# A change to a kernel

A Trainium2 kernel in raw Bass. Each change is traced through the code before it is run; then its result is given, and at the end why.

## The inputs

From the reference program:

~~~python
D_MODEL = 1024
BATCH = 1
SEQ = 512
DEPTH = 2
CHUNK = 64
N_A_LAYERS = DEPTH // 2
N_B_LAYERS = DEPTH - N_A_LAYERS
RWKV_HEAD = 64
RWKV_HEADS = D_MODEL // RWKV_HEAD
DECAY_LORA = 64
A_LORA = 64
GATE_LORA = 160
LNX_EPS = 64e-5
DA_HEAD_DIM = 64
DA_HEADS = D_MODEL // (2 * DA_HEAD_DIM)
DA_V_DIM = 2 * DA_HEAD_DIM
ROPE_DIM = DA_HEAD_DIM // 4
ROPE_THETA = 500000.0
Q_BLOCK = 128
SUBLN_EPS = 1e-5
D_FF = ((8 * D_MODEL + 3 * 256 - 1) // (3 * 256)) * 256
NORM_EPS = 1e-6
MIX_WIDTH = D_MODEL
BRANCH = MIX_WIDTH // 2
GLA_HEADS = 4
GLA_DK = BRANCH // 2 // GLA_HEADS
GLA_DV = BRANCH // GLA_HEADS
GLA_RANK = 16
GLA_TAU = 16.0
GLA_CHUNK = 64
SGU_GROUPS = 4
SGU_CHUNK = 128
SGU_CH = BRANCH // SGU_GROUPS
RET_HEADS = 4
RET_DK = BRANCH // 2 // RET_HEADS
RET_DV = BRANCH // RET_HEADS
RET_CHUNK = 128
ROPE_BASE = 10000.0
POOL_WINDOWS = (2, 4, 8, 16)
POOL_CH = BRANCH // len(POOL_WINDOWS)
DN_ALPHA = (2 * DEPTH) ** 0.25
DN_BETA = (8 * DEPTH) ** -0.25
LN_EPS = 1e-5
def setup_inputs(seed=0):
    out = dict(first_inputs(seed))
    for name, value in second_inputs(seed + 1).items():
        if name != "x":
            out[name + "_2"] = value
    return out
def setup_inputs(seed=0):
    import zlib
    import numpy as np
    out = dict(_drawn_inputs(seed))
    spreads = {}
    factors = {'rw_w1': 3.249,
     'rw_w2': 3.244,
     'rw_lnx_w': 3.751,
     'kv_g': 3.315,
     'k_norm_g': 5.156,
     'da_q_norm_g': 4.976,
     'da_lam_q2': 3.169,
     'da_subln_g': 5.336,
     'l0_b_a_2': 8.0,
     'l0_gla_norm_g_2': 3.67,
     'l0_sgu_ln_g_2': 8.0,
     'l0_sgu_ln_b_2': 31.238,
     'l0_b_s_2': 3.28,
     'l1_ret_norm_g_2': 3.806,
     'l1_pool_scale_2': 8.0,
     'l1_ln_b_2': 2.806}
    for name, (base, spread) in spreads.items():
        noise = np.random.default_rng([zlib.crc32(name.encode()), seed]).standard_normal(out[name].shape)
        drawn = base * np.exp(spread * noise) if base else spread * noise
        out[name] = __import__('jax').numpy.asarray(drawn.astype(out[name].dtype))
    for name, factor in factors.items():
        out[name] = (out[name] * factor).astype(out[name].dtype)
    return out
~~~

## The kernel

This version passes the check below. Parts that the changes do not touch are left out, as marked.

~~~python
from contextlib import ExitStack
import numpy as np
import concourse.bass as bass
from concourse import mybir
F32 = mybir.dt.float32
F32R = mybir.dt.float32r
BF16 = mybir.dt.bfloat16
I32 = mybir.dt.int32
ALU = mybir.AluOpType
ACT = mybir.ActivationFunctionType
AX = mybir.AxisListType
P = 128
S = 512
D = 1024
KT = D // P
# ... lines 16 to 19 left out
CH = 64
# ... lines 21 to 29 left out
CORE_MASKS = ("incl", "strict", "four_t", "four_n", "eye", "lv2", "lv3", "lv4", "lv5")
CST_PARTS = ("ident", "ones", "blkmean", "allmean", "sel64", "sel128", "rot1", "rot2", "incl", "causal", "blk")
# ... lines 32 to 37 left out
def host_constants():
# ... lines 39 to 44 left out
    put("ident", np.eye(P))
# ... lines 46 to 67 left out
    put("incl", same & up)
# ... lines 69 to 193 left out
        self.before = {}
        self.user = {}
    def add(self, key, banks, eng):
        banks = (banks,) if isinstance(banks, int) else tuple(banks)
        self.n[eng] += 1
        self.info[key] = (banks, eng, len(self.order), self.n[eng])
        self.before[key] = [self.user[b] for b in banks if b in self.user]
        for b in banks:
            self.user[b] = ("job", key)
        self.order.append(key)
# ... lines 204 to 228 left out
          42: (("rrb", 0), ("rrb", 1)), 43: (("rrb", 2), ("rrb", 3))}
for _t in range(TT):
    for _at, _what in ((3, ("ks", _t + 1)), (4, ("gu", 2 * _t)), (5, ("gu", 2 * _t + 1)), (6, ("go", 2 * _t)),
                       (7, ("go", 2 * _t + 1))):
        if _what != ("ks", TT):
            EVEN_AT[5 * _t + _at] = (_what,)
    for _at, _what in ((10, ("ks", _t + 1)), (11, ("ru", _t)), (13, ("ro", _t))):
        if _what != ("ks", TT):
            ODD_AT[5 * _t + _at] = (_what,)
    EVEN_AT[23 + _t] = (("smean", _t),)
    EVEN_AT[27 + _t] = (("sq", _t),)
    ODD_AT[29 + _t] = (("rmean", _t),)
    ODD_AT[33 + _t] = (("pool", _t), ("sq", _t))
UNITS = ((0, 0), (1, 1), (0, 1), (1, 0))
NLV = 5
def tt_half(lv, q, r):
# ... lines 245 to 256 stand in the diff
            mine[f"{kind}{lv}"] = [(kind, tt, lv, 0), (kind, tt, lv, 1)]
# ... lines 258 to 264 stand in the diff
            out += [("bt", tt)]
        elif name in chain and tt:
            out += chain[name]
        elif name in mine and t:
            out += mine[name]
    return out
def make_jobs():
    j = Jobs()
    for k in range(KT):
        j.add(("xt", k), 4 + k % 2, "A")
    j.add(("rms", 0), 6, "A")
    j.add(("pv",), 7, "A")
    for n in ("a1", "w1", "a2", "w2", "k", "r", "g1", "v"):
        j.step(n)
    j.add(("ksq",), 4, "A")
    for k in range(KT):
        j.add(("kinv", k), 6 + k % 2, "D")
    low, high, third, fourth = (0, 1), (2, 3), (4, 5), (6, 7)
    for tt in range(TT + 1):
        for what, n, *lv in core_slots(tt):
            if what == "B" and n == KT:
                j.add(("bonus",), 5, "A")
            elif what == "AtX":
                j.add(("AtX", n), low, "D")
            elif what == "An":
                j.add(("An", n), high, "D")
            elif what == "At":
                j.add(("At", n), fourth, "D")
            elif what == "G":
                j.add(("G", n, *lv), high if lv[1] else low, "D")
# ... lines 295 to 303 stand in the diff
                j.add(("X", n), 4, "D")
            elif what == "U":
                j.add(("U", n), fourth, "A")
            elif what == "YS":
                j.add(("S", n), 4, "D")
                j.add(("Y", n), 5, "A")
    for k in range(KT):
        j.add(("gmean", k), 6 + k % 2, "D")
    j.add(("gvar",), 5, "A")
    for k in range(KT):
        j.add(("grstd", k), 4, "D")
        j.add(("vT", k), 5, "D")
        j.add(("bb", k), 6, "A")
        if k % 2:
            s = PL.first["g2"] + k // 2
            pr = (2 * (s % 2), 2 * (s % 2) + 1)
            j.before[("step", s)] = [j.user[b] for b in pr if b in j.user]
# ... lines 321 to 366 left out
        for what, i in EVEN_AT.get(n, ()):
# ... lines 368 to 389 left out
        for what, i in ODD_AT.get(n, ()):
# ... lines 391 to 427 left out
def build(nc, t, out):
    JB = make_jobs()
    ctx = ExitStack()
    with ctx:
# ... lines 432 to 434 left out
        def size(shape, dt):
            n = 2 if dt == BF16 else 4
            for s in shape[1:]:
                n *= s
            return (n + 31) // 32 * 32
        def at(name, shape, dt, offset):
            assert offset + size(shape, dt) <= end, (name, offset + size(shape, dt) - end)
            return nc.alloc_sbuf_tensor_at(name, shape, dt, offset=offset)
        def sb(name, shape, dt=F32):
            r = at(name, shape, dt, top[0])
            top[0] += size(shape, dt)
# ... lines 446 to 464 left out
        X_lo = sb("X_lo", [P, KT, S], F32R)
        arena = top[0]
        def here(offset):
            spot = [offset]
            def alloc(name, shape, dt=F32):
                r = at(name, shape, dt, spot[0])
                spot[0] += size(shape, dt)
                return r
            alloc.spot = spot
            return alloc
        a_ = here(arena)
        xtok = a_("xtok", [P, TT, D])
        prow = [a_("prow0", [P, P]), a_("prow1", [NROWS_B, P])]
        heads_f = a_("heads_f", [16, D])
        lamr = a_("lamr", [1, 256])
        lamp = a_("lamp", [1, 128])
# ... lines 481 to 490 stand in the diff
        kn_lo = here(sgf_at)("kn_lo", [16, S], F32R)
        kn_hi = here(sgf_at + size([P, S], F32))("kn_hi", [16, S], F32R)
        keep = a_("keep", [P, S])
        pchunk = a_("pchunk", [P, KT, NCH])
        mid_hi = a_("mid_hi", [P, S], F32R)
        mid_lo = a_("mid_lo", [P, S], F32R)
        midf_at = a_.spot[0]
        midf = a_("midf", [P, S])
        lvl = here(midf_at)("lvl", [P, len(CORE_MASKS), CH])
        xs = here(midf_at + size([P, len(CORE_MASKS), CH], F32))("xs", [P, KT, CH])
        Ti = here(midf_at - 2 * size([P, S], F32))("Ti", [P, 2, 2, 4, CH])
        b_ = here(midf_at - 2 * size([P, S], F32))
        grow = [b_("grow0", [P, S]), b_("grow1", [P, S])]
        mixk = [rt, here(midf_at + size([P, len(CORE_MASKS), CH], F32))("mixk", [P, S])]
        b_ = here(x_at + size([P, KT, S], F32))
        btok = b_("btok", [P, D])
        ktok = b_("ktok", [P, D])
        state = [b_(f"state{i}", [P, KT, CH]) for i in range(2)]
        us = b_("us", [P, 2, KT, CH])
        b_ = here(w_at)
        TT2 = [b_(f"TT{i}", [P, 2, 2, 2, 4, CH]) for i in range(2)]
        Gs = b_("Gs", [P, 2, KT, CH])
        Rb = b_("Rb", [P, 2, KT, CH])
        Rk = b_("Rk", [P, 2, KT, CH])
        AV = b_("AV", [P, 2, KT, CH])
        b_ = here(raw_at)
        At = b_("At", [P, 2, KT, CH])
        Lm = [b_(f"Lm{i}", [P, 2, KT, CH]) for i in range(2)]
        Ak = b_("Ak", [P, 2, KT, CH])
        b_ = here(arena + size([P, KT, S + 1], F32))
        sg_hi = b_("sg_hi", [P, 2, S], F32R)
        sg_lo = b_("sg_lo", [P, 2, S], F32R)
        gn_hi = b_("gn_hi", [16, S], F32R)
# ... lines 524 to 530 stand in the diff
        hb_lo = a_("hb_lo", [P, FT, S], F32R)
        sgate = a_("sgate", [P, 2, S])
        a_ = here(arena)
        ak = a_("ak", [P, KT, S])
        aq = a_("aq", [P, KT, S])
        av = a_("av", [P, TT, D])
        oT = a_("oT", [P, KT, S])
        rope = a_("rope", [P, 2, S])
        Pb = a_("Pb", [P, 6, S])
        PTs = a_("PTs", [P, 2, S])
        tq2 = a_("tq2", [P, 2, S])
        rth = a_("rth", [16, S])
        n_hi = a_("n_hi", [16, S], F32R)
        n_lo = a_("n_lo", [16, S], F32R)
        a_ = here(arena)
        mix = a_("mix", [P, KT, S])
        eqk = a_("eqk", [P, 4, S])
# ... lines 548 to 553 left out
        svt = here(a_.spot[0])("svt", [P, 2, S])
# ... lines 555 to 563 left out
        even_end = a_.spot[0]
        b_ = here((end - 5 * size([P, S], F32)) // 32 * 32)
        kt2 = b_("kt2", [P, 2, 256])
        posi = here(b_.spot[0])("posi", [P, S], I32)
        sT = b_("sT", [P, 2, S])
        est = [b_(f"est{i}", [P, 4, P]) for i in range(2)]
        assert even_end <= (end - 5 * size([P, S], F32)) // 32 * 32, (even_end - end) / 2048
        a_ = here(arena)
# ... lines 572 to 578 left out
        csn = here(a_.spot[0])("csn", [P, 2, S])
# ... lines 580 to 587 left out
        assert a_.spot[0] <= (end - 5 * size([P, S], F32)) // 32 * 32, (a_.spot[0] - end) / 2048
        a_ = here(arena)
        ost = a_("ost", [P, TT, D])
        psum = ctx.enter_context(nc.psum_tensor("psum", [P, 8, S], F32))
# ... lines 592 to 602 left out
        job_done = sem("job_done")
        job_a, job_d = sem("job_a"), sem("job_d")
# ... lines 605 to 651 left out
        def job_banks(key):
            return JB.info[key][0]
        def wait_done(eng, key):
            eng.wait_ge(job_done, JB.info[key][2] + 1)
        def wait_job(eng, key):
            _, who, _, n = JB.info[key]
            eng.wait_ge(job_a if who == "A" else job_d, n)
# ... lines 659 to 673 left out
        def c_(name, n=P, o=0):
            return cst[:, CST[name] + o:CST[name] + o + n]
# ... lines 676 to 681 left out
        def halves(h):
            return slice(64 * h, 64 * h + 64)
        def blocks(ap):
            return ap.rearrange("p b (k c) -> p (b k) c", c=CH)
        def whole(tile):
            return tile[:, :, :, :].rearrange("p b k c -> p (b k) c")
        def mask(name, n=2 * KT):
            at_ = CORE_MASKS.index(name)
            return lvl[:, at_:at_ + 1, :].to_broadcast([P, n, CH])
# ... lines 691 to 824 left out
        def _(pool):
# ... lines 826 to 855 left out
            for i in range(1, 4):
                low(PL.first_slot["k"] + i)
                for k in range(4 * i - 4, min(4 * i, KT)):
                    pool.wait_ge(w_sum, k + 1)
                    pool.tensor_tensor(u0[:, k, :], rf[:, k, :], u0[:, k, :], ALU.subtract).then_inc(w_before, 1)
# ... lines 861 to 867 left out
            for tt in range(TT):
                wait_job(pool, ("AtX", tt))
                for g in range(2):
                    for slot in range(2):
                        part = TT2[1][:, g, slot, 1, :, :]
                        pool.tensor_tensor(part, part, mask("eye", 4), ALU.add).then_inc(f_ready, 1)
                pool.wait_ge(at_copied, tt + 1)
                for lv in range(2, NLV + 1):
# ... lines 876 to 879 left out
                    pool.tensor_tensor(whole(Lm[(lv + 1) % 2]), whole(At), mask(f"lv{lv}"),
# ... lines 881 to 918 left out
        def _(act):
# ... lines 920 to 1069 left out
            def with_second(k):
                if k < 4:
                    sigmoids("a2", af, "rw_a0", k)
                else:
                    sigmoids("w2", u0, "rw_w0", k - 4)
            def key_tile(k):
                act.activation(sgf[:, k % 2, :], kf[:, k, :], ACT.Square, scale=pcol("rw_k_k", k)).then_inc(sq_k, 1)
                act.wait_ge(w_before, k + 1)
                act.activation(u0[:, k, :], u0[:, k, :], ACT.Exp, scale=-EXPW).then_inc(w_exp, 1)
                if k >= 2:
                    act.wait_ge(key_d, 5 * (k - 2) + 5)
                act.activation(mixk[k % 2][:, :], af[:, k, :], ACT.Identity, bias=oka[:, k:k + 1],
                               scale=pcol("rw_k_a", k)).then_inc(k_gain, 1)
                act.activation(pchunk[:, k, :], rf[:, k, CH - 1:S:CH], ACT.Exp, scale=-EXPW)
                act.activation(grow[k % 2][:, :], rf[:, k, :], ACT.Exp, scale=EXPW).then_inc(k_grow, 1)
                act.wait_ge(k_grow, k + 1)
                act.activation(rf[:, k, :], rf[:, k, :], ACT.Exp, scale=-EXPW).then_inc(r_decay, 1)
# ... lines 1087 to 1095 left out
            for i in range(4):
# ... lines 1097 to 1101 left out
                for m in range(2):
                    last = act.activation(kf[:, 2 * i + m, :], bank(step_banks(s)[m]), ACT.Copy)
# ... lines 1104 to 1136 left out
            for tt in range(TT + 1):
                for what, n, *lv in core_slots(tt):
# ... lines 1139 to 1141 left out
                    elif what == "At":
# ... lines 1143 to 1145 left out
                        act.activation(whole(At), blocks(psum[:, 6:8, :]), ACT.Copy).then_inc(at_copied, 1)
                    elif what == "T":
# ... lines 1148 to 1150 left out
                        if lv[0] < NLV:
                            act.activation(TT2[(lv[0] + 1) % 2][:, lv[1], :, :, :, :].rearrange("p b t k c -> p (b t k) c"),
                                           blocks(psum[:, b:b + 2, :]), ACT.Copy).then_inc(job_a, 1)
# ... lines 1154 to 1156 left out
                    elif what in ("bt", "kt"):
# ... lines 1158 to 1163 left out
                    elif what == "AV":
                        key = ("AV", n)
# ... lines 1166 to 1169 left out
                        act.activation(whole(AV), blocks(psum[:, b:b + 2, :]), ACT.Copy).then_inc(job_a, 1)
                    elif what == "U":
                        key = ("U", n)
                        wait_done(act, key)
                        h = halves(1 - n % 2)
                        act.activation(us[h, :, :, :].rearrange("p b k c -> p (b k) c"), blocks(psum[h, 6:8, :]),
                                       ACT.Copy).then_inc(job_a, 1)
                    elif what == "YS":
                        key = ("Y", n)
                        wait_done(act, key)
                        act.activation(rf[:, :, CH * n:CH * n + CH],
# ... lines 1181 to 1187 left out
            for k in range(KT):
# ... lines 1189 to 1191 left out
                act.activation(pt8[:, k % 2, :], rf[:, k, :], ACT.Square).then_inc(gn_q, 1)
# ... lines 1193 to 1197 left out
            for k in range(KT):
# ... lines 1199 to 1201 left out
                act.activation(pt8[:, 2 + k % 2, :], rf[:, k, :], ACT.Identity, bias=pcol("rw_lnx_b", k),
# ... lines 1203 to 1390 left out
        def _(dve):
# ... lines 1392 to 1450 left out
            def new_state(old, new, key):
                b = bank(job_banks(key)[0]).rearrange("p (h c) -> p h c", h=4)
                for half in range(2):
                    own = c_("blk")[:, 64 * half:64 * half + 1]
# ... lines 1455 to 1459 left out
                ins.then_inc(job_d, 1)
            def layer_norm(n):
# ... lines 1462 to 1470 left out
                dve.tensor_scalar(rt[:, :], bank(job_banks(("lm", n))[0]), 1.0 / D, None, ALU.mult).then_inc(job_d, 1)
# ... lines 1472 to 1519 left out
            def keys(k):
                wait_step(dve, PL.first["k"] + k // 2)
                dve.wait_ge(w_exp, k + 1)
                for to in (u0, af):
                    if to is af:
                        dve.wait_ge(k_gain, k + 1)
                    dve.scalar_tensor_tensor(out=to[:, k, :], in0=kf[:, k, :], scalar=pcol("rw_k_k", k),
# ... lines 1527 to 1529 left out
                dve.tensor_tensor(kf[:, k, :], kf[:, k, :], mixk[k % 2][:, :], ALU.mult).then_inc(key_d, 1)
                dve.wait_ge(k_grow, k + 1)
                dve.tensor_tensor(af[:, k, :], af[:, k, :], grow[k % 2][:, :], ALU.mult).then_inc(key_d, 1)
                dve.wait_ge(key_d, 5 * k + 3)
                dve.tensor_tensor(kf[:, k, :], kf[:, k, :], grow[k % 2][:, :], ALU.mult).then_inc(key_d, 1)
            def key_norm(k):
# ... lines 1536 to 1539 left out
                dve.scalar_tensor_tensor(out=u0[:, k, :], in0=u0[:, k, :], scalar=-1.0, in1=b, op0=ALU.mult,
                                         op1=ALU.mult)
                dve.tensor_tensor(af[:, k, :], af[:, k, :], b, ALU.mult).then_inc(job_d, 1)
            def receptance(i):
# ... lines 1544 to 1546 left out
                for m in range(2):
                    ins = dve.tensor_tensor(rf[:, 2 * i + m, :], rf[:, 2 * i + m, :], bank(step_banks(s)[m]), ALU.mult)
# ... lines 1549 to 1561 left out
            for k in range(KT):
                wait_step(dve, PL.first["w2"] + k // 2)
                dve.tensor_tensor_scan(rf[:, k, :], keep[:, :], u0[:, k, :], 0.0, ALU.mult, ALU.add).then_inc(w_sum, 1)
# ... lines 1565 to 1589 left out
            for tt in range(TT + 1):
                for what, n, *lv in core_slots(tt):
                    if what == "B" and n < KT:
                        if n >= 2:
                            dve.wait_ge(bon_pe, n - 1)
                        dve.scalar_tensor_tensor(out=xf[:, n % 2, :], in0=rf[:, n, :], scalar=pcol("rw_r_k", n),
                                                 in1=kf[:, n, :], op0=ALU.mult, op1=ALU.mult).then_inc(bon_d, 1)
                    elif what in ("AtX", "An"):
# ... lines 1598 to 1601 left out
                        for g in range(2):
                            ins = dve.tensor_tensor(TT2[1][:, g, :, kind, :, :], split_k(psum[:, b:b + 2, :], g),
                                                    lvl[:, None, CORE_MASKS.index("four_t" if kind else "four_n"),
                                                        None, :].to_broadcast([P, 2, 4, CH]), ALU.mult)
                        ins.then_inc(job_d, 1)
                    elif what == "At":
                        key = ("At", n)
                        wait_done(dve, key)
                        dve.tensor_tensor(whole(Lm[0]), blocks(psum[:, 6:8, :]), mask("four_t"), ALU.mult
                                          ).then_inc(job_d, 1)
                    elif what == "G":
                        key = ("G", n, *lv)
                        wait_done(dve, key)
                        b = job_banks(key)[0]
                        dve.tensor_tensor(Gs[:, :, 4 * lv[1]:4 * lv[1] + 4, :], split_k(psum[:, b:b + 2, :], 0),
                                          lvl[:, None, CORE_MASKS.index("eye"), None, :].to_broadcast([P, 2, 4, CH]),
                                          ALU.add).then_inc(job_d, 1)
# ... lines 1619 to 1632 stand in the diff
                        wait_done(dve, key)
                        wait_job(dve, ("AV", n // 2))
                        dve.tensor_tensor(xs[:, :, :], bank(job_banks(key)[0]).rearrange("p (k c) -> p k c", c=CH),
                                          AV[:, n % 2, :, :], ALU.add).then_inc(job_d, 1)
                    elif what == "YS":
                        key = ("S", n)
                        wait_done(dve, ("Y", n))
                        old, new = state[n % 2], state[(n + 1) % 2]
                        dve.tensor_tensor(new[:, :, :], bank(job_banks(key)[0]).rearrange("p (k c) -> p k c", c=CH),
                                          old[:, :, :], ALU.add).then_inc(job_d, 1)
                        wait_job(dve, key)
                        dve.tensor_tensor(new[:, :, :], new[:, :, :], pchunk[:, :, n:n + 1].to_broadcast([P, KT, CH]),
                                          ALU.mult).then_inc(s_new, 1)
            dve.wait_ge(sg_h, 1)
            dve.tensor_tensor(sg_lo[:, 0, :], sgf[:, 0, :], sg_hi[:, 0, :].bitcast(F32), ALU.subtract)
            dve.tensor_tensor(sg_lo[96:128, 1, :], sgf[96:128, 1, :], sg_hi[96:128, 1, :].bitcast(F32), ALU.subtract)
            dve.tensor_tensor(bon_lo[:, :], rt[0:16, :], bon_hi[:, :].bitcast(F32), ALU.subtract).then_inc(sg_l, 1)
            for k in range(KT):
                key = ("gmean", k)
                wait_done(dve, key)
                dve.tensor_tensor(rf[:, k, :], rf[:, k, :], bank(job_banks(key)[0]),
                                  ALU.subtract).then_inc(job_d, 1)
# ... lines 1655 to 1659 left out
            for k in range(KT):
                key = ("grstd", k)
                wait_done(dve, key)
                dve.tensor_tensor(rf[:, k, :], rf[:, k, :], bank(job_banks(key)[0]),
                                  ALU.mult).then_inc(job_d, 1)
# ... lines 1665 to 1667 left out
                dve.tensor_tensor(pt8[:, 4 + k % 2, :], pt8[:, 4 + k % 2, :], bank(job_banks(key)[0]),
                                  ALU.mult).then_inc(job_d, 1)
# ... lines 1670 to 1703 left out
            dve.tensor_copy(col[:, 24:28], bank(job_banks(("rtT",))[0], TT)).then_inc(job_d, 1)
            wait_job(dve, ("rtT",))
            dve.wait_ge(rope_in, 16)
            def att_part(n_, w, src, g, n):
                for what, k in ATT_AT.get(n, ()):
# ... lines 1709 to 1715 left out
                    elif what == "hinv":
                        wait_done(dve, key)
                        dve.scalar_tensor_tensor(out=src[:, k, :], in0=src[:, k, :], scalar=pcol(g),
                                                 in1=bank(job_banks(key)[0]), op0=ALU.mult,
                                                 op1=ALU.mult).then_inc(job_d, 1)
# ... lines 1721 to 1723 left out
            def rotate(n_, src, key, k):
                link(dve.tensor_tensor(tq2[:, 0, :], src[:, k, :], rope[:, 0, :], ALU.mult))
                wait_done(dve, key)
                dve.tensor_tensor(tq2[:, 1, :], bank(job_banks(key)[0]), rope[:, 1, :], ALU.mult).then_inc(job_d, 1)
# ... lines 1728 to 1760 left out
            for k in range(KT):
                key = ("oinv", k)
                wait_done(dve, key)
                dve.scalar_tensor_tensor(out=oT[:, k, :], in0=oT[:, k, :], scalar=col[:, 12:13],
                                         in1=bank(job_banks(key)[0]), op0=ALU.mult, op1=ALU.mult).then_inc(job_d, 1)
# ... lines 1766 to 1776 left out
            for m in range(2):
# ... lines 1778 to 1780 left out
                dve.tensor_scalar(gw[:, 2 + m, :], bank(job_banks(key)[0]), pcol("l0_b_a_2", m), 0.0, ALU.add,
                                  ALU.min).then_inc(job_d, 1)
# ... lines 1783 to 1793 left out
            def even_part(n):
                for what, i in EVEN_AT.get(n, ()):
# ... lines 1796 to 1799 left out
                    if what == "ks":
# ... lines 1801 to 1804 left out
                        for half in range(2):
                            ins = dve.tensor_tensor(
                                sT[:, i % 2, 256 * half:256 * half + 256].rearrange("p (h c) -> p h c", h=2),
                                bank(job_banks(key)[half], 256).rearrange("p (h c) -> p h c", h=2),
                                c_("incl")[:, None, :].to_broadcast([P, 2, P]), ALU.mult)
                        ins.then_inc(job_d, 1)
# ... lines 1811 to 1821 left out
                    elif what == "smean":
                        dve.tensor_tensor(esv[:, i, :], esv[:, i, :], ps, ALU.subtract).then_inc(job_d, 1)
# ... lines 1824 to 1829 left out
                    elif what == "wsT":
                        key = ("wsT",)
                        wait_done(dve, key)
                        dve.tensor_tensor(wsT[:, :, :], bank(job_banks(key)[0]).rearrange("p (g c) -> p g c", g=4),
                                          c_("causal")[:, None, :].to_broadcast([P, 4, P]), ALU.mult
                                          ).then_inc(job_d, 1)
                    elif what == "gorb":
                        dve.scalar_tensor_tensor(out=mix[:, i, :], in0=mix[:, i, :],
                                                 scalar=pcol("l0_gla_norm_g_2", i), in1=ps, op0=ALU.mult,
                                                 op1=ALU.mult).then_inc(job_d, 1)
                    elif what == "srb":
                        dve.scalar_tensor_tensor(out=esv[:, i, :], in0=esv[:, i, :],
                                                 scalar=pcol("l0_sgu_ln_g_2", i), in1=ps, op0=ALU.mult,
                                                 op1=ALU.mult).then_inc(job_d, 1)
# ... lines 1844 to 1846 left out
                    elif what == "sg":
                        dve.wait_ge(gate_p, i + 1)
                        dve.tensor_tensor(mix[:, 4 + i, :], mix[:, 4 + i, :], ps, ALU.mult).then_inc(job_d, 1)
# ... lines 1850 to 1874 left out
            def odd_part(n):
                for what, i in ODD_AT.get(n, ()):
# ... lines 1877 to 1880 left out
                    if what == "rt":
                        dve.tensor_tensor(orw[:, 1, :], ps, csn[:, 1, :], ALU.mult).then_inc(job_d, 1)
# ... lines 1883 to 1890 left out
                    elif what == "ks":
# ... lines 1892 to 1895 left out
                        dve.tensor_tensor(kt2[:, i % 2, :].rearrange("p (h c) -> p h c", h=4),
                                          bank(job_banks(key)[0], 256).rearrange("p (h c) -> p h c", h=4),
                                          cst[:, C_WST:C_WST + 4][:, :, None].to_broadcast([P, 4, HN]),
                                          ALU.mult).then_inc(job_d, 1)
# ... lines 1900 to 1905 left out
                        ins.then_inc(job_d, 1)
# ... lines 1907 to 1930 left out
                    elif what == "pool":
                        wait_product(dve, "ogd")
                        dve.scalar_tensor_tensor(out=omix[:, 4 + i, :], in0=ps, scalar=pcol("l1_pool_scale_2", i),
                                                 in1=ogd[:, i, :], op0=ALU.mult, op1=ALU.mult).then_inc(job_d, 1)
                    elif what == "rmean":
                        dve.tensor_tensor(omix[:, i, :], omix[:, i, :], ps, ALU.subtract).then_inc(job_d, 1)
                    elif what == "inv":
                        head_inverse(("rvar",), 8, on_hi, on_lo)
                    elif what == "rrb":
                        dve.scalar_tensor_tensor(out=omix[:, i, :], in0=omix[:, i, :],
                                                 scalar=pcol("l1_ret_norm_g_2", i), in1=ps, op0=ALU.mult,
                                                 op1=ALU.mult).then_inc(job_d, 1)
# ... lines 1943 to 1951 left out
            for i in range(2):
                for tt in range(1, TT, 2):
                    key = ("out", tt, i)
                    wait_done(dve, key)
                    dve.tensor_copy(ost[:, tt, S * i:S * i + S], bank(job_banks(key)[0])).then_inc(job_d, 1)
        @block.tensor
        def _(pe):
            order = [0]
            def begin(key):
                assert JB.order[order[0]] == key, (JB.order[order[0]], key)
                order[0] += 1
                wait_banks(pe, key)
                return job_banks(key)[0]
# ... lines 1965 to 2027 left out
            def norm_sum(i):
                begin(("rms", i))
                for k in range(KT):
                    pe.wait_ge(sq_ready, 8 * i + k + 1)
                    ins = pe.matmul(bank(6), c_("ones"), square_buffer(i)[:, k % 2, :], start=k == 0, stop=k == KT - 1)
                    ins.then_inc(sq_used if k < KT - 1 else job_done, 1)
            def head_sum(key, n, at, sel):
                b = begin(key)
                for k in range(n):
                    pe.wait_ge(hn_a, at + k + 1)
                    pe.matmul(psum[0:16, b, :], c_(sel, 16, 16 * k), xf[:, k % 2, :], start=k == 0,
                              stop=k == n - 1).then_inc(hn_pe if k < n - 1 else job_done, 1)
            pe.wait_ge(cst_in, 16)
            for k in range(KT):
                pe.wait_ge(x_in[k // 2], 16)
                b = begin(("xt", k))
                for tt in range(TT):
                    ins = pe.transpose(psum[:, b, P * tt:P * tt + P], xtok[:, tt, P * k:P * k + P], c_("ident"))
# ... lines 2046 to 2049 left out
            pe.transpose(psum[:, b, 0:P], prow[0][:, :], c_("ident"))
            pe.transpose(psum[:, b, P:P + NROWS_B], prow[1][:, :], cst[0:NROWS_B, CST["ident"]:CST["ident"] + NROWS_B]
                         ).then_inc(job_done, 1)
            def beside(name, i):
                def part(k):
                    key = (name, i, k)
                    if key in HEAD_SUM_AT:
# ... lines 2057 to 2062 left out
                        pe.matmul(psum[0:16, 4, :], c_("sel64", 16, 16 * n), sgf[:, n % 2, :], start=n == 0,
# ... lines 2064 to 2094 left out
            def product64(out, left, right, units=UNITS, ks=range(KT)):
                for k in ks:
                    for q, r in units:
                        ins = pe.matmul(out(q, r, k), left(q, r, k), right(q, r, k), start=True, stop=True,
                                        skip_group_check=True)
                return ins
            def tok(tt, r):
                return slice(P * tt + CH * r, P * tt + CH * r + CH)
            def pairs(key, tt, left, right, half):
                b = begin((key, tt))
                product64(lambda q, r, k: psum[halves(half(q, r)), b + q, CH * k:CH * k + CH],
                          lambda q, r, k: left[halves(q), k, tok(tt, r)],
                          lambda q, r, k: right[halves(q), k, tok(tt, r)]).then_inc(job_done, 1)
            for tt in range(TT + 1):
                for what, n, *lv in core_slots(tt):
                    if what == "B" and n:
                        if n == 1:
                            wait_banks(pe, ("bonus",))
                        elif n == KT:
                            order[0] += 1
                        pe.wait_ge(bon_d, n)
                        pe.matmul(psum[0:16, 5, :], c_("sel64", 16, 16 * (n - 1)), xf[:, (n - 1) % 2, :],
                                  start=n == 1, stop=n == KT).then_inc(bon_pe if n < KT else job_done, 1)
                    elif what == "AtX":
                        pairs("AtX", n, af, u0, lambda q, r: q ^ r)
                    elif what == "An":
                        pairs("An", n, u0, af, lambda q, r: r)
# ... lines 2122 to 2132 stand in the diff
                            wait_job(pe, ("An", n))
                            wait_job(pe, ("At", n))
                        else:
                            pe.wait_ge(level_ready, (NLV - 1) * n + lv - 1)
                            wait_job(pe, ("T", n, lv - 1, g))
                        b = begin(("G", n, lv, g))
                        left, inv = Lm[(lv + 1) % 2], inverse(lv, g, 0)
                        product64(lambda q, r, k: psum[halves(tt_half(lv, q, r)), b + r, CH * k:CH * k + CH],
                                  lambda q, r, k: left[halves(r), q, 4 * g + k, :],
                                  lambda q, r, k: inv[halves(r), tt_slot(lv, q, r), k, :],
                                  ks=range(4)).then_inc(job_done, 1)
                    elif what == "T":
                        lv, g = lv
                        wait_job(pe, ("G", n, lv, g))
                        if lv == 1:
                            pe.wait_ge(f_ready, 4 * n + 2 * g + 2)
                        b = begin(("T", n, lv, g))
                        inv = inverse(lv, g, 1)
                        if lv < NLV:
                            product64(lambda q, r, k: psum[halves(r), b + tt_half(lv, q, r), CH * k:CH * k + CH],
                                      lambda q, r, k: inv[halves(tt_half(lv, q, r)), tt_slot(lv, q, r), k, :],
                                      lambda q, r, k: Gs[halves(tt_half(lv, q, r)), r, 4 * g + k, :], ks=range(4))
                        at_ = 4 if lv < NLV else 0
                        product64(lambda q, r, k: psum[halves(tt_half(lv + 1, q, r)), b + tt_half(lv, q, r),
                                                       CH * (at_ + k):CH * (at_ + k) + CH],
                                  lambda q, r, k: Gs[halves(tt_half(lv, q, r)), r, 4 * g + k, :],
                                  lambda q, r, k: inv[halves(tt_half(lv, q, r)), tt_slot(lv, q, r), k, :],
                                  ks=range(4)).then_inc(job_done, 1)
                    elif what == "AV":
                        wait_job(pe, ("Ak", n))
                        wait_product(pe, "v")
                        b = begin(("AV", n))
                        product64(lambda q, r, k: psum[halves(q), b + r, CH * k:CH * k + CH],
                                  lambda q, r, k: Ak[halves(r), q, k, :],
                                  lambda q, r, k: vt[halves(r), n, CH * (2 * k + q):CH * (2 * k + q) + CH]
                                  ).then_inc(job_done, 1)
                    elif what == "kt":
                        b = begin(("kt", n))
                        for j in range(KT):
                            ins = pe.transpose(psum[:, b + j // 4, P * (j % 4):P * (j % 4) + P],
                                               kf[:, j, P * n:P * n + P], c_("ident"))
                        ins.then_inc(job_done, 1)
                    elif what == "bt":
                        if n < TT:
                            pe.wait_ge(at_copied, n + 1)
# ... lines 2178 to 2186 stand in the diff
                        if n:
                            pe.wait_ge(s_new, n)
                        b = begin(("X", n))
                        wait_banks(pe, ("Y", n))
                        y = job_banks(("Y", n))[0]
                        def read(q, k):
                            pe.matmul(psum[halves(q), y, CH * k:CH * k + CH], old[halves(q), k, :], rf[halves(q), k, ck],
                                      start=k == 0, stop=False, skip_group_check=True)
                        def give(q, k):
                            return pe.matmul(psum[halves(q), b, CH * k:CH * k + CH], u0[halves(q), k, ck],
                                             old[halves(q), k, :], start=True, stop=True, skip_group_check=True)
                        for k in range(KT):
                            read(0, k)
                            give(1, k)
                        for k in range(KT):
                            read(1, k)
                            ins = give(0, k)
                        ins.then_inc(job_done, 1)
                    elif what == "U":
                        wait_job(pe, ("X", n))
                        if n % 2 == 0:
                            wait_job(pe, ("T", n // 2, NLV, 0))
                            wait_job(pe, ("T", n // 2, NLV, 1))
                            if n // 2 + 1 < TT:
                                pe.wait_ge(at_copied, n // 2 + 2)
                        b = begin(("U", n))
                        r = n % 2
                        product64(lambda q, r, k: psum[halves(1 - r), b + q, CH * k:CH * k + CH],
                                  lambda q, r, k: Ti[halves(q), k // 4, tt_slot(NLV + 1, q, r), k % 4, :],
                                  lambda q, r, k: xs[halves(q), k, :], units=((0, r), (1, r))).then_inc(job_done, 1)
                    elif what in ("SY", "YS"):
                        hv, hu = halves(n % 2), halves(1 - n % 2)
# ... lines 2219 to 2225 stand in the diff
                            pe.wait_ge(sy_done, n + 1)
                            order[0] += 2
                        st, y = job_banks(("S", n))[0], job_banks(("Y", n))[0]
                        for k in range(KT):
                            for q in range(2):
                                c, ck = slice(CH * (2 * k + q), CH * (2 * k + q) + CH), slice(CH * k, CH * k + CH)
                                v, u = vt[hv, n // 2, c], us[hu, q, k, :]
                                if what == "SY":
                                    pe.matmul(psum[halves(q), y, ck], v, Rk[hv, q, k, :],
                                              start=False, stop=False, skip_group_check=True)
                                    ins = pe.matmul(psum[halves(q), st, ck], btok[hu, c], u,
                                                    start=k == 0, stop=False, skip_group_check=True)
                                else:
                                    pe.matmul(psum[halves(q), st, ck], ktok[hv, c], v,
                                              start=False, stop=True, skip_group_check=True)
                                    ins = pe.matmul(psum[halves(q), y, ck], u, Rb[hu, q, k, :],
                                                    start=False, stop=True, skip_group_check=True)
# ... lines 2243 to 2246 left out
            def gvar(k):
# ... lines 2248 to 2250 left out
                pe.matmul(psum[0:16, 5, :], c_("sel64", 16, 16 * k), pt8[:, k % 2, :], start=k == 0,
                          stop=k == KT - 1).then_inc(gn_pe if k < KT - 1 else job_done, 1)
            wait_job(pe, ("Y", NCH - 1))
            for k in range(KT):
                b = begin(("gmean", k))
                pe.matmul(bank(b), c_("blkmean"), rf[:, k, :], start=True, stop=True).then_inc(job_done, 1)
# ... lines 2257 to 2262 left out
            for k in range(KT):
# ... lines 2264 to 2266 left out
                for tt in range(TT):
                    ins = pe.transpose(psum[:, b, P * tt:P * tt + P], vt[:, tt, P * k:P * k + P], c_("ident"))
# ... lines 2269 to 2299 left out
            def att_part(w, src, n):
                for what, k in ATT_AT.get(n, ()):
                    at = 8 * "qk".index(w)
                    if what == "sq":
# ... lines 2304 to 2308 left out
                        pe.matmul(psum[0:16, job_banks(("hsq", w))[0], :], c_("sel64", 16, 16 * k),
# ... lines 2310 to 2315 left out
                    elif what == "rot":
                        wait_job(pe, ("hinv", w, k))
                        b = begin(("rot", w, k))
                        pe.matmul(bank(b), c_("rot1"), src[:, k, :], start=True, stop=True).then_inc(job_done, 1)
# ... lines 2320 to 2334 left out
            def values(i):
# ... lines 2336 to 2341 left out
                for kt in range(tq + 1):
                    ins = pe.matmul(psum[:, b, P * tq:P * tq + P], av[:, kt, P * hd:P * hd + P],
                                    PTs[:, i % 2, P * kt:P * kt + P], start=kt == 0, stop=kt == tq)
# ... lines 2345 to 2350 left out
            for i in range(n_i):
# ... lines 2352 to 2357 left out
                for kt in range(i % TT + 1):
                    ins = pe.transpose(psum[:, b, P * kt:P * kt + P], Pb[:, 2 * (i % 3), P * kt:P * kt + P],
                                       c_("ident"))
# ... lines 2361 to 2380 left out
            def keys_and_scores(name, tt, qk):
                tk = slice(P * tt, P * tt + P)
                b = begin((name + "kt", tt))
                for m in range(2):
                    ins = pe.transpose(psum[:, b, P * m:P * m + P], qk[:, 2 + m, tk], c_("ident"))
# ... lines 2386 to 2399 left out
            def outputs(key, tt, tok, state_, q, v):
                b = begin(key)
                n = tok.stop - tok.start
                for h in range(4):
                    o = psum[:, b, n * h:n * h + n]
                    pe.matmul(o, state_[:, h, :], q[:, h // 2, P * tt + tok.start:P * tt + tok.stop], start=True,
                              stop=False)
                    at = P * HEAD_SLOT[h]
                    ins = pe.matmul(o, v[:, tt, P * h:P * h + P], sT[:, tt % 2, at + tok.start:at + tok.stop],
                                    start=False, stop=True)
                ins.then_inc(job_done, 1)
            def even_part(n):
                for what, i in EVEN_AT.get(n, ()):
# ... lines 2413 to 2422 left out
                    elif what == "smean":
                        b = begin(("smean", i))
                        pe.matmul(bank(b), c_("allmean"), esv[:, i, :], start=True, stop=True).then_inc(job_done, 1)
                    elif what == "sq":
# ... lines 2427 to 2429 left out
                        for q, key in enumerate((("gosq",), ("svar",))):
                            pe.wait_ge(hn_a, 24 + 2 * i + q + 1)
                            pe.matmul(psum[0:16, job_banks(key)[0], :], c_("sel128", 16, 16 * i), xf[:, q, :],
# ... lines 2433 to 2435 left out
                    elif what == "wsT":
                        b = begin(("wsT",))
                        for g in range(4):
                            ins = pe.transpose(psum[:, b, P * g:P * g + P], ws[:, g, :], c_("ident"))
# ... lines 2440 to 2444 left out
                    elif what == "svT":
                        pe.wait_ge(sv_ready, i + 1)
                        b = begin(("svT", i))
                        for tt in range(TT):
                            ins = pe.transpose(psum[:, b, P * tt:P * tt + P], esv[:, i, P * tt:P * tt + P],
                                               c_("ident"))
# ... lines 2451 to 2464 left out
            def layer_norm(n):
                name = ("eo", "oo")[n]
                def sum_pair(i):
                    wait_step(pe, PL.first[name] + i)
                    for k in (2 * i, 2 * i + 1):
                        ins = pe.matmul(bank(job_banks(("lm", n))[0]), c_("ones"), x[:, k, :], start=k == 0,
# ... lines 2471 to 2483 left out
                for k in range(KT):
                    pe.wait_ge(sq_ready, 8 * (4 + n) + k + 1)
                    pe.matmul(bank(b), c_("ones"), xf[:, k % 2, :], start=k == 0, stop=k == KT - 1
# ... lines 2487 to 2492 left out
            def odd_part(n):
                for what, i in ODD_AT.get(n, ()):
                    if what == "rt":
                        wait_product(pe, "ok")
                        b = begin(("rt", i))
                        pe.matmul(bank(b), c_("rot2"), oqk[:, i, :], start=True, stop=True).then_inc(job_done, 1)
# ... lines 2499 to 2513 left out
                    elif what == "rmean":
                        wait_job(pe, ("ro", TT - 1))
                        b = begin(("rmean", i))
                        pe.matmul(bank(b), c_("allmean"), omix[:, i, :], start=True, stop=True
                                  ).then_inc(job_done, 1)
                    elif what == "sq":
# ... lines 2520 to 2524 left out
                        pe.matmul(psum[0:16, job_banks(("rvar",))[0], :], c_("sel128", 16, 16 * i),
# ... lines 2526 to 2535 left out
            for i in range(2):
                for tt in range(TT):
# ... lines 2538 to 2540 left out
                    for j in range(4):
                        ins = pe.transpose(psum[:, b, P * j:P * j + P], x[:, 4 * i + j, P * tt:P * tt + P], c_("ident"))
# ... lines 2543 to 2569 left out
~~~

## The check

Each version is built for the chip and then run in the instruction-level simulator with its race detector on. The run must end, and the outputs must be finite and agree with the reference within bounds. A version can fail by a data race, a semaphore race, a deadlock, NaN or inf, wrong values, a read of memory that it has not written, or a refusal by the build. The simulator fills memory that was never written with NaN and refuses most reads of bytes that still belong to an earlier tile.

## Change 1, to the kernel above

~~~diff
--- before.py
+++ after.py
@@ -245,12 +245,12 @@
     return q ^ r if lv % 2 else q
 def tt_slot(lv, q, r):
     return q if lv == 1 else tt_half(lv - 1, q, r)
-BONUS_AFTER = ("G1", "T1", "G2", "T2", "G3", "T3", "G4", "T4", "G5")
+BONUS_AFTER = ("G1", "T1", "G2", "T2", "G3", "T3", "G4", "T4", "Ak")
 def core_slots(tt):
     t, c = tt < TT, 2 * (tt - 1)
     mine = {
         "start": [("AtX", tt), ("An", tt), ("At", tt)],
-        "Ak": [("Ak", tt)], "AV": [("AV", tt)], "Rb": [("Rb", tt)], "Rk": [("Rk", tt)], "kt": [("kt", tt)],
+        "Ak": [("Ak", tt)], "AV": [("AV", tt)], "Rb": [("Rb", tt)], "kt": [("kt", tt)],
     }
     for lv in range(1, NLV + 1):
         for kind in "GT":
@@ -258,7 +258,7 @@
     chain = {f"{kind}{i}": [(kind, c + i)] for kind in ("X", "U", "SY", "YS") for i in range(2)}
     out = []
     for name in ("start", "X0", "G1", "U0", "T1", "SY0", "G2", "YS0", "T2", "bt", "G3", "X1", "T3", "U1", "G4", "SY1",
-                 "T4", "YS1", "Ak", "G5", "Rb", "T5", "AV", "Rk", "kt"):
+                 "T4", "YS1", "Ak", "G5", "Rb", "T5", "AV", "kt"):
         if not tt and name in BONUS_AFTER:
             out += [("B", BONUS_AFTER.index(name))]
         if name == "bt":
@@ -295,9 +295,9 @@
             elif what == "T":
                 j.add(("T", n, *lv), high if lv[1] else low, "A")
             elif what == "Ak":
-                j.add(("Ak", n), fourth, "D")
-            elif what in ("Rb", "Rk"):
-                j.add((what, n), third, "D")
+                j.add(("Ak", n), third + fourth, "D")
+            elif what == "Rb":
+                j.add(("Rb", n), third, "D")
             elif what in ("AV", "kt", "bt"):
                 j.add((what, n), fourth, "A")
             elif what == "X":
@@ -481,10 +481,8 @@
         a_ = here(arena)
         h_sb = a_("h_sb", [P, KT, S + 1])
         kf = a_("kf", [P, KT, S])
-        raf = here(a_.spot[0])("raf", [P, 2 * KT, S])
-        rf = a_("rf", [P, KT, S])
-        af = a_("af", [P, KT, S])
-        u0 = a_("u0", [P, KT, S])
+        ura = a_("ura", [P, 3, KT, S])
+        u0, rf, af = ura[:, 0, :, :], ura[:, 1, :, :], ura[:, 2, :, :]
         vt = here(arena)("vt", [P, TT, D])
         sgf_at = a_.spot[0]
         sgf = a_("sgf", [P, 2, S])
@@ -524,7 +522,7 @@
         gn_lo = b_("gn_lo", [16, S], F32R)
         bon_hi = b_("bon_hi", [16, S], F32R)
         bon_lo = b_("bon_lo", [16, S], F32R)
-        b_ = here(arena + size([P, KT, S + 1], F32) + 2 * size([P, KT, S], F32))
+        b_ = here(arena + size([P, KT, S + 1], F32) + size([P, KT, S], F32))
         pt8 = b_("pt8", [P, 8, S])
         a_ = here(arena)
         hb_hi = a_("hb_hi", [P, FT, S], F32R)
@@ -1619,14 +1617,14 @@
                     elif what == "Ak":
                         key = ("Ak", n)
                         wait_done(dve, key)
-                        b = job_banks(key)[0]
-                        dve.tensor_tensor(whole(Ak), blocks(psum[:, b:b + 2, :]), mask("strict"), ALU.mult
-                                          ).then_inc(job_d, 1)
-                    elif what in ("Rb", "Rk"):
+                        both = psum[:, 4:8, :].rearrange("p b (k a c) -> p (b k) a c", a=2, c=CH)
+                        dve.tensor_tensor(whole(Ak), both[:, :, 0, :], mask("strict"), ALU.mult)
+                        dve.tensor_tensor(whole(Rk), both[:, :, 1, :], mask("incl"), ALU.mult).then_inc(job_d, 1)
+                    elif what == "Rb":
                         key = (what, n)
                         wait_done(dve, key)
                         b = job_banks(key)[0]
-                        dve.tensor_tensor(whole(Rb if what == "Rb" else Rk), blocks(psum[:, b:b + 2, :]), mask("incl"),
+                        dve.tensor_tensor(whole(Rb), blocks(psum[:, b:b + 2, :]), mask("incl"),
                                           ALU.mult).then_inc(job_d, 1)
                     elif what == "X":
                         key = ("X", n)
@@ -2122,11 +2120,13 @@
                     elif what == "At":
                         pairs("At", n, af, u0, lambda q, r: r)
                     elif what == "Ak":
-                        pairs("Ak", n, kf, u0, lambda q, r: r)
+                        b = begin(("Ak", n))
+                        product64(lambda q, r, k: psum[halves(r), b + 2 * q + k // 4,
+                                                       P * (k % 4):P * (k % 4) + P].rearrange("p (a c) -> p a c", a=2),
+                                  lambda q, r, k: kf[halves(q), k, tok(n, r)],
+                                  lambda q, r, k: ura[halves(q), 0:2, k, tok(n, r)]).then_inc(job_done, 1)
                     elif what == "Rb":
                         pairs("Rb", n, af, rf, lambda q, r: 1 - r)
-                    elif what == "Rk":
-                        pairs("Rk", n, kf, rf, lambda q, r: r)
                     elif what == "G":
                         lv, g = lv
                         if lv == 1:
@@ -2178,9 +2178,9 @@
                         b = begin(("bt", n))
                         m = P if n < TT else CH
                         for j in range(KT):
-                            at_ = KT * S + S * j + P * n - CH
+                            at_ = 2 * KT * S + S * j + P * n - CH
                             ins = pe.transpose(psum[0:m, b + j // 4, P * (j % 4):P * (j % 4) + P],
-                                               raf[:, :, :].rearrange("p k s -> p (k s)")[:, at_:at_ + m], c_("ident"))
+                                               ura[:, :, :, :].rearrange("p a k s -> p (a k s)")[:, at_:at_ + m], c_("ident"))
                         ins.then_inc(job_done, 1)
                     elif what == "X":
                         old, ck = state[n % 2], slice(CH * n, CH * n + CH)
@@ -2219,7 +2219,7 @@
                         if what == "SY":
                             wait_job(pe, ("bt", (n + 1) // 2))
                             wait_job(pe, ("kt", n // 2))
-                            wait_job(pe, ("Rk", n // 2))
+                            wait_job(pe, ("Ak", n // 2))
                             wait_job(pe, ("U", n))
                             wait_banks(pe, ("S", n))
                         else:
~~~

### Trace

**Step 1, the hunks.**
- `BONUS_AFTER`: the last entry goes from "G5" to "Ak", so ("B", 8) is emitted just before Ak at tt=0.
- `core_slots`: the Rk slot is gone from both the dict and the order.
- `make_jobs`: Ak takes `third + fourth` = banks 4 to 7; Rb keeps banks 4 and 5; the Rk job is gone.
- Allocation: `raf` and three separate tiles become `ura` [P,3,KT,S], with u0, rf, af as views 0, 1, 2. `pt8` moves down by one 16 KiB block.
- DVE: the Ak slot does two masked copies, into Ak and Rk; the Rb branch stands alone.
- PE: Ak is one product of 128 output columns, reading u0 and rf together; the Rk product is gone.
- PE bt: the flat offset is now `2 * KT * S`.
- PE SY: waits for Ak instead of Rk.

**Step 2, bonus against bank 5.** Would Ak overwrite the open bonus sum? At tt=0 the names in order give B0 at G1, B1 at T1, and so on up to B7 at T4 and B8 at Ak. The name order has T4, YS1, Ak, G5. `make_jobs` adds ("bonus",) on bank 5 at B8 and then Ak on banks 4..7, so `before[Ak]` holds bonus for bank 5. PE issues the eighth bonus matmul, with `stop=n == KT` and job_done, bumps `order[0]`, then `begin(("Ak", 0))` finds its key. Its bank wait covers the ACT copy of bonus. Bank 5 has no other user between B1 and B8 at tt=0, since X, S and Y need tt ≥ 1. Closed by the order of the two adds.

**Step 3, deadlock around B8.** PE at B8 waits `bon_d` ≥ 8, and the eighth increment is DVE's B7 at slot T4, guarded by bon_pe ≥ 6. Neither needs Ak. ACT's bonus branch is in left-out lines, but it iterates the same `core_slots`, and the items before it on ACT are the T4 copies. The A numbering still follows slot order, bonus before T5. No cycle appears.

**Step 4, Ak's four banks for later tt.** At tt=1 the earlier users are S(1) on bank 4, Y(1) on 5 and U(1) on 6 and 7. S(1) is a DVE job, the other two are ACT jobs, and all three follow PE work issued before Ak(1). Afterwards Rb (4,5) and AV (6,7) find Ak as user and wait its DVE job. G5 goes to banks 0..3. No engine reads a bank that PE then writes unguarded.

**Step 5, the matmul.** Output is `psum[halves(r), 4 + 2*q + k//4, 128*(k%4) : +128]` seen as [64,2,64]; the moving operand is `ura[halves(q), 0:2, k, tok]`, [64,2,64] with an outer step of 4096 elements along the partition; stationary is kf [64,64]. Partitions come from dim 0 only, and each output stays in one bank: k%4=3 ends at column 512.

Do two row tiles share a bank? Row tile q=0 writes banks 4 and 5, q=1 writes 6 and 7. They are disjoint, which is what the Trainium skill's PSUM page asks of different row tiles. Every matmul has start and stop with no later accumulation, so the clearing of written-bits over the bank and quadrant harms nothing.

**Step 6, layout on the reader.** `"p b (k a c) -> p (b k) a c"` over four banks: the b step is 512, the inner k step 128, so the merge is regular with 16 entries. The entry is (2q + k//4)*4 + k%4 = 8q + k. First, q=0,k=0 is entry 0; middle, q=0,k=5 is bank 5 column 128, entry 5; last, q=1,k=7 is bank 7 column 384, entry 15. `whole(Ak)` and `whole(Rk)` index 8q+k likewise, and a=0 is u0 with the strict mask, a=1 is rf with incl. The removed code had output half r for both products, also kept. Each DVE instruction has one PSUM input and one SBUF mask, with fp32 SBUF output. Shapes are [128,16,64] throughout.

**Step 7, one increment for two writes.** Only the Rk write increments job_d. AV on PE waits Ak's job and reads the first output. The ScalarE/VectorE queues are strict FIFO by the Trainium skill's PSUM page, and the increment fires at completion of the later instruction on the same queue. The earlier write is covered.

**Step 8, is rf ready when Ak reads it?** At tt=0 Ak reads rf earlier than Rb did. PE has waited `bon_d` ≥ 8, and DVE's bonus products themselves read every rf tile after receptance. Within the core, ACT writes rf only for chunks of tile tt-1 while Ak reads tile tt. Chunk n of the current tile is overwritten only after Y(n) is done, an iteration later. Closed.

**Step 9, reuse of Rk.** Ak(tt) on DVE overwrites Rk, read by SY for chunks 2(tt-1) and 2(tt-1)+1. At tt=1: SY0, SY1, YS1, then Ak(1) on PE. DVE waits job_done for Ak(1), and matmuls complete in program order, so SY's reads are over. SY at tt=2 then reads tile 1's Rk. Correct.

**Step 10, the wait that the removed Rk carried.** The old wait for Rk also implied Rb was done, as job_d is a counter and Rk came later. YS reads `Rb[hu, q, k, :]`. Is that still covered? `before[X(2)]` has bank 4's last user Rb(1), and U(n) does `wait_job(pe, ("X", n))`; DVE's X number is above Rb's. SY and YS follow that U on PE. Bank 5's last user before Y(2) is Rb(1) too. Covered.

**Step 11, bt offset.** af is view 2, starting at 8192 flat. n=0, j=0 reads 8128..8255: the last 64 columns of rf tile 7, then af. That is written data, the same neighbour as in the old raf, which had rf before af. n=2, j=3 starts 192 columns into af tile 3. n=4, j=7 reads 448..511 of tile 7, ending at 12288, inside ura.

**Step 12, pt8.** Offsets from arena after h_sb: kf 0, u0 16 KiB, rf 32, af 48. pt8 is now exactly u0; had it kept its offset it would hit rf. Its first write follows gmean, which follows `wait_job(pe, ("Y", NCH - 1))`; u0's last core read is X(7), earlier on PE. rf stays intact during group norm. Left-out lines could use u0 late, but none printed after X does. The sg/gn/bon tiles still fill kf only. Three 16 KiB blocks replace three, so sgf_at and everything after is unchanged.

**Step 13, views in place of handles.** u0, rf and af are sliced with ints, ranges, steps and halves, as views like `c_` results are. `if to is af` compares the same object. No printed line uses a handle-only feature.

**Step 14, weighing.** No fault was found. The riskiest new access is the Ak product into bank 5 at tt=0 beside bonus, closed by bonus being added before Ak at B8. Next is the lost cover for Rb, closed by X's bank wait and `wait_job(pe, ("X", n))`. The remaining doubt lies in left-out lines that might use u0 or the old layout. The forecast is that the version passes.

Verdict before the run: it passes the check (chance of passing: 88 in 100).

### Result

The version passed the check. It also gave the right result on a Trainium2 chip.

## Why change 1 passed

A near version read memory that it had not written, or went out of bounds:

~~~text
RuntimeError: Attempt to read data for sbuf tensor ura_74 (id: 31) accessed memory that's potentially conflicting with
  - pt8_111 (line 442, 
~~~

From that version to this one:

~~~diff
--- before.py
+++ after.py
@@ -523,5 +523,5 @@
         bon_hi = b_("bon_hi", [16, S], F32R)
         bon_lo = b_("bon_lo", [16, S], F32R)
-        b_ = here(arena + size([P, KT, S + 1], F32) + 2 * size([P, KT, S], F32))
+        b_ = here(arena + size([P, KT, S + 1], F32) + size([P, KT, S], F32))
         pt8 = b_("pt8", [P, 8, S])
         a_ = here(arena)
~~~

The easiest place to break it was the hand-computed base of `pt8`. It is not tied to the tiles it overlays. `kf` begins at `arena + size([P, KT, S + 1], F32)`, and each [P, KT, S] block takes 16,384 bytes. The order behind `kf` used to be `rf`, `af`, `u0`, so the old `+ 2 * size([P, KT, S], F32)` landed on `af`. With `u0, rf, af = ura[:, 0, :, :], ura[:, 1, :, :], ura[:, 2, :, :]` the same sum lands on `rf`. Group norm still needs that block, as in `act.activation(pt8[:, k % 2, :], rf[:, k, :], ACT.Square)`. The passing line adds one block only, so `pt8`, itself 16,384 bytes, covers exactly `u0`. The last printed read of `u0` in the core is in X.

The near version differs in that one line. Its message reports a read of `ura` that conflicts with `pt8`. The message does not print the reading instruction; a read of `rf` in group norm is likely. The rule comes from the message and the check: most reads of a tile's bytes are refused while they still belong to another tile that has taken them. In the kernel before the change the same two-block offset was safe because `af` stood there.

The trace in hindsight. The forecast was right. Step 12 decided it: it placed `u0`, `rf`, `af` at 16, 32 and 48 KiB after h_sb and said that with the old offset `pt8` "would hit rf", which agrees with the near version's message. Recounted, those offsets hold, and so do step 11's 8128..8255 and its end at 12288. Step 3 rested on ACT's left-out bonus branch, and step 12 on left-out lines for the waits before ACT writes `pt8` and for late uses of `u0`. The pass settles those doubts for the simulator's check. The separate chip run gave the right result, which shows no harm there in that run.

To carry over. When blocks inside an arena are merged or reordered, recompute every overlay placed by a hand-written offset, name the block it now covers, and check that this block's last read comes before the overlay's first write.
